# Ordering of the query-times-state matmuls against the chunk output in the delta-rule recurrence, with a semaphore exchanged

A Trainium2 kernel in raw Bass, reviewed for correctness before it was run.

## The reference

~~~python
import jax, jax.numpy as jnp
from jax import lax
import numpy as np
D_MODEL = 1024
BATCH = 1
SEQ = 512
DEPTH = 2
A_WIDTH = 512
A_GROUPS = 8
A_CHUNK = 128
B_HEADS = 8
B_NOPE = 64
B_ROPE = 32
B_VDIM = 64
B_QK = B_NOPE + B_ROPE
B_Q_LORA = 384
B_KV_LORA = 256
Q_BLOCK = 128
ROPE_BASE = 10000.0
C_HEADS = 8
C_DK = 64
C_DV = 64
C_CONV = 4
C_CHUNK = 64
C_QKV = C_HEADS * (2 * C_DK + C_DV)
C_Z = C_HEADS * C_DV
N_BRANCH = 3
BRANCH_WIDTH = 512
D_FF = 4 * D_MODEL
EPS = 1e-6
SPLIT_SIZES = (A_WIDTH, A_WIDTH, B_Q_LORA, B_KV_LORA, B_ROPE, C_QKV, C_Z, C_HEADS, C_HEADS, N_BRANCH * D_MODEL)
D_IN = 2 * A_WIDTH + B_Q_LORA + B_KV_LORA + B_ROPE + C_QKV + C_Z + 2 * C_HEADS + N_BRANCH * D_MODEL
kernel_name = "hybrid_gated_gmlp_mla_deltanet"
def rms_norm(x, g):
    xf = x.astype(jnp.float32)
    y = xf * lax.rsqrt(jnp.mean(xf * xf, axis=-1, keepdims=True) + EPS)
    return (y * g.astype(jnp.float32)).astype(x.dtype)
def l2_normalize(x):
    xf = x.astype(jnp.float32)
    return xf * lax.rsqrt(jnp.sum(xf * xf, axis=-1, keepdims=True) + EPS)
def rope_tables(positions):
    half = B_ROPE // 2
    inv_freq = 1.0 / (ROPE_BASE ** (jnp.arange(half, dtype=jnp.float32) / half))
    ang = positions.astype(jnp.float32)[..., None] * inv_freq
    return jnp.cos(ang)[:, :, None, :], jnp.sin(ang)[:, :, None, :]
def rope_tail(x, cos, sin):
    half = B_ROPE // 2
    x_pass = x[..., :B_NOPE]
    x1 = x[..., B_NOPE:B_NOPE + half].astype(jnp.float32)
    x2 = x[..., B_NOPE + half:].astype(jnp.float32)
    rot = jnp.concatenate([x1 * cos - x2 * sin, x1 * sin + x2 * cos], axis=-1)
    return jnp.concatenate([x_pass, rot.astype(x.dtype)], axis=-1)
def spatial_gating_branch(a_u, a_v, sgu_norm_g, w_s, b_s):
    b, s, _ = a_u.shape
    n = s // A_CHUNK
    u = jax.nn.gelu(a_u, approximate=False)
    v = rms_norm(jax.nn.gelu(a_v, approximate=False), sgu_norm_g)
    vg = v.reshape(b, n, A_CHUNK, A_GROUPS, A_WIDTH // A_GROUPS)
    tril = jnp.tril(jnp.ones((A_CHUNK, A_CHUNK), dtype=bool))
    w = jnp.where(tril[None], w_s, jnp.zeros_like(w_s))
    sv = jnp.einsum('gts,bnsgc->bntgc', w, vg) + b_s.T[:, :, None]
    return u * sv.reshape(b, s, A_WIDTH)
def causal_block_attention(q, k, v):
    b, s, h, dq = q.shape
    nb = s // Q_BLOCK
    qb = q.reshape(b, nb, Q_BLOCK, h, dq).transpose(1, 0, 2, 3, 4)
    key_pos = jnp.arange(s)
    scale = dq ** -0.5
    def one_block(args):
        q_blk, i = args
        q_pos = i * Q_BLOCK + jnp.arange(Q_BLOCK)
        sc = jnp.einsum('bqhd,bkhd->bhqk', q_blk, k, preferred_element_type=jnp.float32) * scale
        sc = jnp.where(key_pos[None, :] <= q_pos[:, None], sc, -jnp.inf)
        p = jax.nn.softmax(sc, axis=-1)
        return jnp.einsum('bhqk,bkhv->bqhv', p.astype(v.dtype), v)
    out = lax.map(one_block, (qb, jnp.arange(nb)))
    return out.transpose(1, 0, 2, 3, 4).reshape(b, s, h, v.shape[-1])
def mla_branch(q_lat, kv_lat, k_rope, cos, sin, q_lat_norm_g, w_q_up, kv_lat_norm_g, w_kv_up, q_norm_g, k_norm_g):
    b, s, _ = q_lat.shape
    q = (rms_norm(q_lat, q_lat_norm_g) @ w_q_up).reshape(b, s, B_HEADS, B_QK)
    kv = (rms_norm(kv_lat, kv_lat_norm_g) @ w_kv_up).reshape(b, s, B_HEADS, B_NOPE + B_VDIM)
    k_nope, v = kv[..., :B_NOPE], kv[..., B_NOPE:]
    k = jnp.concatenate([k_nope, jnp.broadcast_to(k_rope[:, :, None, :], (b, s, B_HEADS, B_ROPE))], axis=-1)
    q = rope_tail(rms_norm(q, q_norm_g), cos, sin)
    k = rope_tail(rms_norm(k, k_norm_g), cos, sin)
    o = causal_block_attention(q, k, v)
    return o.reshape(b, s, B_HEADS * B_VDIM)
def causal_depthwise_conv(x, w):
    c = x.shape[-1]
    return lax.conv_general_dilated(x, w[:, None, :].astype(x.dtype), window_strides=(1,),
                                    padding=[(C_CONV - 1, 0)], dimension_numbers=('NWC', 'WIO', 'NWC'),
                                    feature_group_count=c)
def chunked_gated_delta_rule(q, k, v, g, beta):
    b, s, h, dk = q.shape
    dv = v.shape[-1]
    n = s // C_CHUNK
    q = q * (dk ** -0.5)
    def chunk(x):
        return x.reshape(b, n, C_CHUNK, h, -1).transpose(0, 3, 1, 2, 4)
    qc, kc, vc = chunk(q), chunk(k), chunk(v)
    gc = jnp.cumsum(g.reshape(b, n, C_CHUNK, h).transpose(0, 3, 1, 2), axis=-1)
    bc = beta.reshape(b, n, C_CHUNK, h).transpose(0, 3, 1, 2)
    tril = jnp.tril(jnp.ones((C_CHUNK, C_CHUNK), dtype=bool))
    strict = jnp.tril(jnp.ones((C_CHUNK, C_CHUNK), dtype=bool), -1)
    diff = gc[..., :, None] - gc[..., None, :]
    decay = jnp.exp(jnp.where(tril, diff, -jnp.inf))
    k_beta = kc * bc[..., None]
    v_beta = vc * bc[..., None]
    lower = jnp.where(strict, jnp.einsum('bhncd,bhnsd->bhncs', k_beta, kc) * decay, 0.0)
    a_mat = lower + jnp.eye(C_CHUNK, dtype=lower.dtype)
    rhs = jnp.concatenate([v_beta, k_beta * jnp.exp(gc)[..., None]], axis=-1)
    sol = lax.linalg.triangular_solve(a_mat, rhs, left_side=True, lower=True, unit_diagonal=True)
    u, w = sol[..., :dv], sol[..., dv:]
    intra = jnp.where(tril, jnp.einsum('bhncd,bhnsd->bhncs', qc, kc) * decay, 0.0)
    xs = tuple(jnp.moveaxis(t, 2, 0) for t in (qc, kc, u, w, intra, gc))
    def step(state, inp):
        q_i, k_i, u_i, w_i, a_i, g_i = inp
        v_new = u_i - jnp.einsum('bhck,bhkv->bhcv', w_i, state)
        o = (jnp.einsum('bhck,bhkv->bhcv', q_i * jnp.exp(g_i)[..., None], state)
             + jnp.einsum('bhcs,bhsv->bhcv', a_i, v_new))
        g_last = g_i[..., -1]
        state = (state * jnp.exp(g_last)[..., None, None]
                 + jnp.einsum('bhck,bhcv->bhkv', k_i * jnp.exp(g_last[..., None] - g_i)[..., None], v_new))
        return state, o
    state0 = jnp.zeros((b, h, dk, dv), dtype=jnp.float32)
    _, o = lax.scan(step, state0, xs)
    return o.transpose(1, 0, 3, 2, 4).reshape(b, s, h, dv)
def gated_deltanet_branch(c_qkv, c_z, c_b, c_a, conv_w, a_log, dt_bias, o_norm_g):
    b, s, _ = c_qkv.shape
    qkv = jax.nn.silu(causal_depthwise_conv(c_qkv, conv_w))
    q, k, v = jnp.split(qkv, [C_HEADS * C_DK, 2 * C_HEADS * C_DK], axis=-1)
    q = l2_normalize(q.reshape(b, s, C_HEADS, C_DK))
    k = l2_normalize(k.reshape(b, s, C_HEADS, C_DK))
    v = v.reshape(b, s, C_HEADS, C_DV).astype(jnp.float32)
    beta = jax.nn.sigmoid(c_b.astype(jnp.float32))
    g = -jnp.exp(a_log.astype(jnp.float32)) * jax.nn.softplus(c_a.astype(jnp.float32) + dt_bias.astype(jnp.float32))
    o = chunked_gated_delta_rule(q, k, v, g, beta)
    o = rms_norm(o, o_norm_g) * jax.nn.silu(c_z.reshape(b, s, C_HEADS, C_DV).astype(jnp.float32))
    return o.reshape(b, s, C_HEADS * C_DV).astype(c_qkv.dtype)
def setup_inputs(seed: int = 0) -> dict:
    key = jax.random.key(seed)
    ks = jax.random.split(key, 24)
    f32 = jnp.float32
    def nrm(k, shape, scale):
        return jax.random.normal(k, shape, f32) * scale
    def gain(k, shape):
        return 1.0 + 0.02 * jax.random.normal(k, shape, f32)
    x = jax.random.normal(ks[0], (BATCH, SEQ, D_MODEL), f32)
    offset = jax.random.randint(ks[1], (BATCH, 1), 0, 4096, dtype=jnp.int32)
    positions = offset + jnp.arange(SEQ, dtype=jnp.int32)[None, :]
    dt = jnp.exp(jax.random.uniform(ks[15], (DEPTH, C_HEADS), f32) * (jnp.log(0.1) - jnp.log(0.001)) + jnp.log(0.001))
    return {
        "x": x,
        "positions": positions,
        "norm1_g": gain(ks[2], (DEPTH, D_MODEL)),
        "w_in": nrm(ks[3], (DEPTH, D_MODEL, D_IN), D_MODEL ** -0.5),
        "sgu_norm_g": gain(ks[4], (DEPTH, A_WIDTH)),
        "w_spatial": nrm(ks[5], (DEPTH, A_GROUPS, A_CHUNK, A_CHUNK), A_CHUNK ** -0.5),
        "b_spatial": gain(ks[6], (DEPTH, A_GROUPS, A_CHUNK)),
        "q_lat_norm_g": gain(ks[7], (DEPTH, B_Q_LORA)),
        "w_q_up": nrm(ks[8], (DEPTH, B_Q_LORA, B_HEADS * B_QK), B_Q_LORA ** -0.5),
        "kv_lat_norm_g": gain(ks[9], (DEPTH, B_KV_LORA)),
        "w_kv_up": nrm(ks[10], (DEPTH, B_KV_LORA, B_HEADS * (B_NOPE + B_VDIM)), B_KV_LORA ** -0.5),
        "q_norm_g": gain(ks[11], (DEPTH, B_QK)),
        "k_norm_g": gain(ks[12], (DEPTH, B_QK)),
        "conv_w": nrm(ks[13], (DEPTH, C_CONV, C_QKV), C_CONV ** -0.5),
        "a_log": jnp.log(jax.random.uniform(ks[14], (DEPTH, C_HEADS), f32, 1.0, 16.0)),
        "dt_bias": dt + jnp.log(-jnp.expm1(-dt)),
        "o_norm_g": gain(ks[16], (DEPTH, C_DV)),
        "w_branch": nrm(ks[17], (DEPTH, N_BRANCH, BRANCH_WIDTH, D_MODEL), BRANCH_WIDTH ** -0.5),
        "w_out": nrm(ks[18], (DEPTH, D_MODEL, D_MODEL), D_MODEL ** -0.5),
        "norm2_g": gain(ks[19], (DEPTH, D_MODEL)),
        "w_ff1": nrm(ks[20], (DEPTH, D_MODEL, D_FF), D_MODEL ** -0.5),
        "w_ff2": nrm(ks[21], (DEPTH, D_FF, D_MODEL), D_FF ** -0.5),
    }
def reference(x, positions, norm1_g, w_in, sgu_norm_g, w_spatial, b_spatial, q_lat_norm_g, w_q_up,
              kv_lat_norm_g, w_kv_up, q_norm_g, k_norm_g, conv_w, a_log, dt_bias, o_norm_g,
              w_branch, w_out, norm2_g, w_ff1, w_ff2):
    b, s, d = x.shape
    cos, sin = rope_tables(positions)
    split_points = [int(c) for c in np.cumsum(SPLIT_SIZES)[:-1]]
    for l in range(DEPTH):
        h = rms_norm(x, norm1_g[l])
        proj = h @ w_in[l]
        a_u, a_v, q_lat, kv_lat, k_rope, c_qkv, c_z, c_b, c_a, gates = jnp.split(proj, split_points, axis=-1)
        y_a = spatial_gating_branch(a_u, a_v, sgu_norm_g[l], w_spatial[l], b_spatial[l])
        y_b = mla_branch(q_lat, kv_lat, k_rope, cos, sin, q_lat_norm_g[l], w_q_up[l],
                         kv_lat_norm_g[l], w_kv_up[l], q_norm_g[l], k_norm_g[l])
        y_c = gated_deltanet_branch(c_qkv, c_z, c_b, c_a, conv_w[l], a_log[l], dt_bias[l], o_norm_g[l])
        branches = jnp.stack([y_a, y_b, y_c], axis=2)
        y = jnp.einsum('bsnc,ncd->bsnd', branches, w_branch[l])
        gate = jax.nn.sigmoid(gates.reshape(b, s, N_BRANCH, d))
        merged = jnp.einsum('bsnd,bsnd->bsd', gate, y)
        x = x + merged @ w_out[l]
        h2 = rms_norm(x, norm2_g[l])
        x = x + jnp.square(jax.nn.relu(h2 @ w_ff1[l])) @ w_ff2[l]
    return x
_drawn_inputs = setup_inputs
def setup_inputs(seed=0):
    import zlib
    import numpy as np
    out = dict(_drawn_inputs(seed))
    spreads = {}
    factors = {'norm1_g': 2.69,
     'sgu_norm_g': 8.0,
     'b_spatial': 6.48,
     'q_lat_norm_g': 8.0,
     'kv_lat_norm_g': 8.0,
     'q_norm_g': 8.0,
     'k_norm_g': 8.0,
     'o_norm_g': 6.561}
    for name, (base, spread) in spreads.items():
        noise = np.random.default_rng([zlib.crc32(name.encode()), seed]).standard_normal(out[name].shape)
        drawn = base * np.exp(spread * noise) if base else spread * noise
        out[name] = __import__('jax').numpy.asarray(drawn.astype(out[name].dtype))
    for name, factor in factors.items():
        out[name] = (out[name] * factor).astype(out[name].dtype)
    return out
~~~

## The kernel before

This version failed with a data race:

~~~text
PsumBankConflict: PSUM bank conflict (core 0): PE WRITE(ps) and the earlier PE WRITE(ps) both use PSUM bank 3, partitions 64-95, and nothing orders them: the earlier instruction is PE instruction #960 and engine PE is only synchronized with PE instructions through #956. PSUM collision: two Tensor Engine matmuls from different row tiles (stationary operands at SBUF partitions 0 and 64, tiling mode 64x64) write the same PSUM bank quadrant (partitions 64-127 and 64-127) without ordering. The PE array runs different row tiles of one tiling mode concurrently; on trn2 this is NRT error 1004 (PSUM_COLLISION) at 4 or more fp32 columns per matmul and silently wrong sums at 1-2 columns. Order the two with a semaphore wait, or put them on different banks. (neuron-cc's scheduler fences such pairs, in a pass concourse does not run; Tile serializes the accesses to each PSUM bank.)
Prior Instruction I-1245 :  PE Matmult out=[dt.float32@ps_set+263872:[[4096, 64], [1, 64]]] in=[dt.float32@state_set+192:[[256, 64], [1, 64]], dt.float32@kqe_set+3264:[[4096, 64], [1, 64]]] start_tensor_calc=False stop_tensor_calc=False tile_size=(64, 64) tile_position=(0, 64) 
Current Instruction I-1255 :  PE Matmult out=[dt.float32@ps_set+263680:[[4096, 64], [1, 64]]] in=[dt.float32@vnew_set+33024:[[512, 64], [1, 64]], dt.float32@gated_set+262656:[[4096, 64], [1, 64]]] start_tensor_calc=False stop_tensor_calc=False tile_size=(64, 64) tile_position=(64, 64) 
~~~

Parts that the change does not touch are left out, as marked.

~~~python
from contextlib import ExitStack
import numpy as np
import concourse.bass as bass
from concourse import mybir
F32 = mybir.dt.float32
F32R = mybir.dt.float32r
I32 = mybir.dt.int32
BF16 = mybir.dt.bfloat16
ALU = mybir.AluOpType
ACT = mybir.ActivationFunctionType
AX = mybir.AxisListType
P = 128
DEPTH = 2
SEQ = 512
D = 1024
TT = SEQ // P
KD = D // P
A_WIDTH, A_GROUPS = 512, 8
HEADS = 8
PAIRS = HEADS // 2
NOPE, ROPE, VDIM = 64, 32, 64
QK = NOPE + ROPE
Q_LORA, KV_LORA = 384, 256
CHUNK, CDIM = 64, 64
CHUNKS = SEQ // CHUNK
CONV = 4
FF = 4 * D
EPS = 1e-6
ROPE_BASE = 10000.0
NEG = -1.0e30
A_U, A_V = 0, 512
Q_LAT = 1024
KV_LAT = Q_LAT + Q_LORA
K_ROPE = KV_LAT + KV_LORA
C_Q = K_ROPE + ROPE
C_K, C_V = C_Q + 512, C_Q + 1024
C_Z = C_Q + 1536
C_B = C_Z + 512
C_A = C_B + HEADS
GATES = C_A + HEADS
D_IN = GATES + 3 * D
MISC_A, MISC_B, MISC_ROPE = 0, 32, 64
def chains(step):
    return [(par, step - par) for par in range(2) if 0 <= step - par < CHUNKS]
TILES = (
# ... lines 46 to 52 left out
TILE_NO = {t: n for n, t in enumerate(TILES)}
# ... lines 54 to 67 left out
UNITS = unit_order()
UNIT_NO = {u: n for n, u in enumerate(UNITS)}
U = len(UNITS)
UCOLS = 1024
RAW, RING = 2, 4
FF0 = UNIT_NO[("ff1", 0)]
assert U % RING == 0 and FF0 % RING == 0
CST = {}
_at = 0
for _name, _n in (("ident", P), ("incl", P), ("ind", PAIRS * 8), ("block", P), ("ones", P), ("causal", P), ("tril", P),
                  ("freq", ROPE // 2), ("pair", PAIRS * P), ("sel", HEADS * P), ("strict", P), ("level", 6 * P), ("reset", SEQ)):
    CST[_name] = (_at, _at + _n)
    _at += _n
NCST = _at
NCST_F32 = CST["pair"][0]
LOW, STACK = 32, 32 + HEADS
FRONT, BACK = 1920, 304
PRM = {}
_at = 0
for _name, _n in (("g1", KD), ("g2", KD), ("sgu", 4), ("qlat", 3), ("kvlat", 2), ("onorm", 1), ("conv", 12 * CONV),
                  ("qg", ROPE), ("kg", ROPE), ("qgt", 1), ("kgt", 1), ("alog", 1), ("dt", 1), ("bsp", P), ("wsp", A_GROUPS * P)):
    PRM[_name] = (_at, _at + _n)
    _at += _n
NPRM = _at
ROUND = 1.5 * 2.0 ** 23
TWO_PI = (6.28125, 8117 * 2.0 ** -22, 2 * np.pi - 6.28125 - 8117 * 2.0 ** -22)
ROPE_STEPS = 16
class Steps:
    def __init__(self):
        self.n = 0
    def next(self):
        self.n += 1
        return self.n
class PerLayer:
    unit_split = U; unit_done = U
    x_stored = 16; prm_loaded = 16; x_loaded = 16
    h_lo = 16; x_copied = 16; sq_ready = 16; acc_step = 14; stat_summed = 2; rl_done = 2; rstd_ready = 2
    act_tile = 12; csq_ready = 8; csq_summed = 8
    soft_abs = 1; soft_ln = 1; soft_done = 1; decay_rows = 1; g_turned = 1; g_token = 1; cum_done = 1; ln_done = 1; egl_done = 1
    weights_done = 1; rows_split = 1; a_turned = 1; c_turned = 1; b_turned = 1; a_rows = 1; c_rows = 1; bsplit_ready = 1; token_done = 1
    expo_done = 8; decay_done = 8; gram_done = 8; gated_done = 8; k_turned = 4; v_turned = 4; tok_scaled = 8
    qk_bcast = 8; qk_exp = 8; kqe_done = 8
    lanes_in = 1; lanes_zero = 1; lanes_set = 1; inv_step = 62; inv_placed = 3
    lower_done = 4; lower_copied = 4; corner_done = 4; corner_placed = 4
    state_zero = 1; ws_done = 8; r_ready = 8; tr_done = 9; vnew_done = 9; supd_done = 8; sdec_done = 7; state_done = 8; o_done = 9; o_copied = 9
    osq_ready = 4; osum_ready = 4; o_root = 4; oinv_ready = 4; on_done = 4; o_token_turned = 4
    z_scaled = 4; z_ready = 4; oval_ready = 4; bval_ready = 4; b_hi = 10; b_lo = 10
    gate_scaled = 24; y_read = 24; m_ready = 8; m_hi = 8; m_lo = 8
    lsq_ready = 5; lsq_step = 5; lln_done = 2; linv_ready = 2; lat_val = 5; lat_hi = 5; lat_lo = 5; kr_turned = 1; kr_copied = 1; kr_placed = 1
    up_done = 12; up_copied = 16; rope_tables = 1; qkss_ready = 2; qk_root = 2; qkr_ready = 2; qk_scaled = 1; rope_first = 3; rope_second = 3; rope_high = 3; qk_ready = 3; qk_turned = 8
    qk_copied_a = 6; qk_copied_v = 2
    score_done = 32; row_max = 32; max_done = 32; prob_done = 32; pT_done = 32; pT_copied = 32; pv_done = 16
    pinv_ready = 4; inv_spread = 4; inv_copied = 4; ob_ready = 4
    av_ready = 4; asq_ready = 4; asq_step = 4; ainv_ready = 1; au_ready = 4; av_scaled = 4; av_turned = 4; vtok_ready = 4
    wsp_masked = 1; wsp_turned = 2; wsp_copied = 2; sv_done = 4
    sums_full = 30; x_added = 40; relu_done = 32; f_hi = 32; f_lo = 32; fsq_step = 32
    bank_read = 27
def hybrid_trunk(nc, stream, params, x, positions, constants, out):
    with ExitStack() as ctx:
        def sb(name, shape, dt=F32):
            return ctx.enter_context(nc.sbuf_tensor(name, shape, dt))
        def sem(name):
            return ctx.enter_context(nc.semaphore(name))
        identb, causalb = sb("identb", [P, P], BF16), sb("causalb", [P, P], BF16)
        krope, trig = sb("krope", [P, TT, ROPE]), sb("trig", [P, 2, TT, ROPE // 2])
        sb("front", [P, (FRONT - 1536) // 4])
        hHi, hLo = sb("hHi", [P, KD, SEQ], F32R), sb("hLo", [P, KD, SEQ], F32R)
        wraw = sb("wraw", [P, RAW, UCOLS])
        wHi, wLo = sb("wHi", [P, RING, UCOLS], F32R), sb("wLo", [P, RING, UCOLS], F32R)
        cst, prm = sb("cst", [P, NCST_F32]), sb("prm", [P, NPRM])
        identr, inclr = sb("identr", [P, P], F32R), sb("inclr", [P, CHUNK], F32R)
        headr, pairr = sb("headr", [P, HEADS, P], F32R), sb("pairr", [P, 2, PAIRS, P], F32R)
        posi, posf = sb("posi", [P, TT], I32), sb("posf", [P, TT])
        epsb, epsb64, epsqk = sb("epsb", [P, 1]), sb("epsb64", [P, 1]), sb("epsqk", [P, 1])
        rstdT = sb("rstdT", [P, SEQ])
        token = sb("token", [P, 2, TT, HEADS])
        eglb, expa = sb("eglb", [P, PAIRS, CHUNKS + 1]), sb("expa", [HEADS, 1])
        sgn = sb("sgn", [STACK, 1])
        slope, tri = sb("slope", [STACK, 1]), sb("tri", [P, P])
# ... lines 147 to 151 left out
        def at(kib, name, shape, dt=F32):
            with ExitStack() as below:
                if kib:
                    below.enter_context(nc.sbuf_tensor(f"below_{name}", [P, kib * 256], F32))
                return below.enter_context(nc.sbuf_tensor(name, shape, dt))
# ... lines 157 to 176 left out
        r, vnew = at(56, "r", [P, PAIRS, 64]), at(58, "vnew", [P, 2, PAIRS, 64])
        state, sdec = at(88, "state", [P, PAIRS, 64]), at(90, "sdec", [P, PAIRS, 64])
        o_tm, osq = at(16, "o_tm", [P, TT, 512]), at(84, "osq", tile2)
        szz, oval = at(104, "szz", [P, 4, SEQ]), at(8, "oval", [P, 4, SEQ])
# ... lines 181 to 194 left out
        fLo = [at(80, "fLo0", [P, 8, SEQ], F32R), at(48, "fLo1", [P, 8, SEQ], F32R)]
        relu = at(96, "relu", tile2)
        ps = ctx.enter_context(nc.psum_tensor("ps", [P, 8, 512], F32))
        def c(name, i=0, n=None, parts=P):
            a, b = CST[name]
            return cst[0:parts, a + i * (n or 0):(a + (i + 1) * n if n else b)]
        def p(name, i=None, parts=P):
            a, b = PRM[name]
            return prm[0:parts, a:b] if i is None else prm[0:parts, a + i:a + i + 1]
        ident = c("ident")
        const_zero, tri_done = sem("const_zero"), sem("tri_done")
        ident_in, tables_in, consts_done = sem("ident_in"), sem("tables_in"), sem("consts_done")
        x_in, x_turned = [sem(f"x{part}_in") for part in range(4)], sem("x_turned")
        rope_step, trig_done = sem("rope_step"), sem("trig_done")
        raw_loaded = [sem(f"raw{slot}_loaded") for slot in range(RAW)]
        unit_high = sem("unit_high")
        split_begun = sem("split_begun")
        unit_split, unit_done = sem("unit_split"), sem("unit_done")
        x_stored, prm_loaded, x_loaded = sem("x_stored"), sem("prm_loaded"), sem("x_loaded")
        h_lo, x_copied, sq_ready = sem("h_lo"), sem("x_copied"), sem("sq_ready")
        acc_step, stat_summed, rl_done, rstd_ready = sem("acc_step"), sem("stat_summed"), sem("rl_done"), sem("rstd_ready")
        act_tile, csq_ready, csq_summed = sem("act_tile"), sem("csq_ready"), sem("csq_summed")
        soft_abs, soft_ln, soft_done, cum_done = sem("soft_abs"), sem("soft_ln"), sem("soft_done"), sem("cum_done")
        decay_rows, g_turned, g_token, ln_done = sem("decay_rows"), sem("g_turned"), sem("g_token"), sem("ln_done")
        egl_done, weights_done, rows_split = sem("egl_done"), sem("weights_done"), sem("rows_split")
        a_turned, c_turned, b_turned = sem("a_turned"), sem("c_turned"), sem("b_turned")
        a_rows, c_rows, bsplit_ready, token_done = sem("a_rows"), sem("c_rows"), sem("bsplit_ready"), sem("token_done")
        expo_done, decay_done, gram_done, gated_done = sem("expo_done"), sem("decay_done"), sem("gram_done"), sem("gated_done")
        k_turned, v_turned, tok_scaled = sem("k_turned"), sem("v_turned"), sem("tok_scaled")
        qk_bcast, qk_exp, kqe_done = sem("qk_bcast"), sem("qk_exp"), sem("kqe_done")
        lanes_in, lanes_zero, lanes_set = sem("lanes_in"), sem("lanes_zero"), sem("lanes_set")
        inv_step, inv_placed = sem("inv_step"), sem("inv_placed")
        lower_done, lower_copied, corner_done = sem("lower_done"), sem("lower_copied"), sem("corner_done")
        corner_placed = sem("corner_placed")
        state_zero, ws_done, r_ready, tr_done = sem("state_zero"), sem("ws_done"), sem("r_ready"), sem("tr_done")
        vnew_done, supd_done, sdec_done, state_done = sem("vnew_done"), sem("supd_done"), sem("sdec_done"), sem("state_done")
        o_done, o_copied = sem("o_done"), sem("o_copied")
        osq_ready, osum_ready, o_root, oinv_ready = sem("osq_ready"), sem("osum_ready"), sem("o_root"), sem("oinv_ready")
        on_done, o_token_turned = sem("on_done"), sem("o_token_turned")
        z_scaled, gate_scaled = sem("z_scaled"), sem("gate_scaled")
        z_ready, oval_ready, bval_ready = sem("z_ready"), sem("oval_ready"), sem("bval_ready")
        b_hi, b_lo = sem("b_hi"), sem("b_lo")
        y_read, m_ready, m_hi, m_lo = sem("y_read"), sem("m_ready"), sem("m_hi"), sem("m_lo")
        lsq_ready, lsq_step, linv_ready, lat_val = sem("lsq_ready"), sem("lsq_step"), sem("linv_ready"), sem("lat_val")
        lln_done = sem("lln_done")
        lat_hi, lat_lo, kr_turned, kr_copied = sem("lat_hi"), sem("lat_lo"), sem("kr_turned"), sem("kr_copied")
        kr_placed = sem("kr_placed")
        rope_tables, qk_scaled, row_max_done = sem("rope_tables"), sem("qk_scaled"), sem("row_max_done")
        rope_first, rope_high, rope_second = sem("rope_first"), sem("rope_high"), sem("rope_second")
        up_done, up_copied, qkss_ready = sem("up_done"), sem("up_copied"), sem("qkss_ready")
        qk_root = sem("qk_root")
        qkr_ready, qk_ready, qk_turned, qk_copied_a = sem("qkr_ready"), sem("qk_ready"), sem("qk_turned"), sem("qk_copied_a")
        qk_copied_v = sem("qk_copied_v")
        score_done, max_done, prob_done, pT_done = sem("score_done"), sem("max_done"), sem("prob_done"), sem("pT_done")
        pT_copied, pv_done, pinv_ready = sem("pT_copied"), sem("pv_done"), sem("pinv_ready")
        inv_spread, inv_copied, ob_ready = sem("inv_spread"), sem("inv_copied"), sem("ob_ready")
        asq_ready, asq_step, ainv_ready, av_scaled = sem("asq_ready"), sem("asq_step"), sem("ainv_ready"), sem("av_scaled")
        au_ready, av_ready = sem("au_ready"), sem("av_ready")
        av_turned, vtok_ready, wsp_masked, wsp_turned = sem("av_turned"), sem("vtok_ready"), sem("wsp_masked"), sem("wsp_turned")
        wsp_copied, sv_done = sem("wsp_copied"), sem("sv_done")
        sums_full, x_added, relu_done = sem("sums_full"), sem("x_added"), sem("relu_done")
        f_hi, f_lo, fsq_step = sem("f_hi"), sem("f_lo"), sem("fsq_step")
        out_turned, ost_copied, out_stored = sem("out_turned"), sem("ost_copied"), sem("out_stored")
        vector_step, scalar_step = sem("vector_step"), sem("scalar_step")
        bank_read = [sem(f"bank_read{bank}") for bank in range(2)]
        per = PerLayer
        def bank_of(n):
            return ps[:, n % 2]
        def output_bank(i):
# ... lines 264 to 304 left out
        def _(pe):
            pe.wait_ge(ident_in, 16)
            for layer in range(DEPTH):
# ... lines 308 to 350 left out
                def turn_out(d):
# ... lines 352 to 356 left out
                    last.then_inc(out_turned, 1)
                def project(tile, steps=range(KD)):
                    n, u = TILE_NO[tile], UNIT_NO[tile]
                    if steps[0] == 0:
                        if n >= 2:
                            pe.wait_ge(bank_read[n % 2], layer * per.bank_read + n // 2)
                        pe.wait_ge(unit_split, layer * per.unit_split + u + 1)
                    slot = u % RING
                    for k in steps:
                        if n == 0:
                            pe.wait_ge(h_lo, layer * per.h_lo + k + 1)
                        last = passes(bank_of(n), (wHi, wLo), np.s_[:, slot, k * P:(k + 1) * P], (hHi, hLo), np.s_[:, k], k == 0, k == KD - 1)
                    if steps[-1] == KD - 1:
                        last.then_inc(unit_done, 1)
                def sum_squares(i):
# ... lines 372 to 484 left out
                def recur(step):
# ... lines 486 to 490 left out
                    else:
                        pe.wait_ge(state_done, layer * per.state_done + step)
                        for j in range(PAIRS):
                            for par, m in both:
                                if m:
                                    last = mm(S(2)[hs(m), j * 64:j * 64 + 64], kqe[cs(par), j, m // 2, m % 2, 0], state[cs(par), j], start=True, stop=True)
                        last.then_inc(ws_done, 1)
                        if step < CHUNKS:
                            project(("av", 1), range(step, step + 1))
                        else:
                            turn_delta_output(0)
                        pe.wait_ge(r_ready, layer * per.r_ready + step)
                    for j in range(PAIRS):
                        for par, m in both:
                            h = 2 * j + par
                            last = mm(S(2)[hs(m), 256 + j * 64:256 + j * 64 + 64], gated[hs(m), m // 2, 0, h],
                                      r[hs(m), j] if m else rhsv[hs(m), 0, h * 64:h * 64 + 64], start=True, stop=True)
                    last.then_inc(tr_done, 1)
                    if step == 0:
                        project(("av", 1), range(0, 1))
                    if step == 1:
                        pe.wait_ge(corner_placed, layer * per.corner_placed + 4)
                    if step >= 2:
                        pe.wait_ge(o_copied, layer * per.o_copied + step - 1)
                    for j in range(PAIRS):
                        for par, m in both:
                            if m:
                                mm(S(step % 2)[hs(m), j * 64:j * 64 + 64], kqe[cs(par), j, m // 2, m % 2, 1], state[cs(par), j],
                                   start=j == 0, stop=False, skip_group_check=True)
                    pe.wait_ge(vnew_done, layer * per.vnew_done + step + 1)
                    if step < CHUNKS:
                        for j in range(PAIRS):
                            for par, m in both:
                                if m < CHUNKS - 1:
                                    h = 2 * j + par
                                    last = mm(S(3)[cs(par), j * 64:j * 64 + 64], kend[hs(m), m // 2, h * 64:h * 64 + 64], vnew[hs(m), step % 2, j],
                                              start=True, stop=True)
                        last.then_inc(supd_done, 1)
                    if step == 0:
                        pe.wait_ge(corner_placed, layer * per.corner_placed + 4)
                    chunk_output(step)
                def chunk_output(step):
                    for j in range(PAIRS):
                        for par, m in chains(step):
                            hs = np.s_[64 * (m % 2):64 * (m % 2) + 64]
                            last = mm(S(step % 2)[hs, j * 64:j * 64 + 64], gated[hs, m // 2, 1, 2 * j + par], vnew[hs, step % 2, j],
                                      start=m == 0 and j == 0, stop=j == PAIRS - 1, skip_group_check=True)
                    last.then_inc(o_done, 1)
                def turn_delta_output(tt):
                    pe.wait_ge(on_done, layer * per.on_done + tt + 1)
                    if tt >= 2:
                        pe.wait_ge(oval_ready, layer * per.oval_ready + tt - 1)
                    for j in range(PAIRS):
                        last = nc.tensor.transpose(S(4 + tt % 2)[:, j * P:(j + 1) * P], o_tm[:, tt, j * P:(j + 1) * P], ident)
                    last.then_inc(o_token_turned, 1)
                def branch_out(br, first, beside=None):
                    for d2 in range(4):
                        if d2 == 0 and first == 0:
                            project((f"gate{br}", 0), range(0, 2))
                            turn_delta_output(2)
                            project((f"gate{br}", 0), range(2, 6))
                            turn_delta_output(3)
                            project((f"gate{br}", 0), range(6, KD))
                        else:
                            project((f"gate{br}", 2 * d2))
                        if d2 == 0 and first == 1:
                            sum_av()
                        project((f"gate{br}", 2 * d2 + 1))
                        if d2 == 0:
                            pe.wait_ge(b_lo, layer * per.b_lo + (2, 6, 10)[first])
                        u = UNIT_NO[(f"y{br}", d2)]
                        slot = u % RING
                        pe.wait_ge(unit_split, layer * per.unit_split + u + 1)
                        for i in range(2):
                            n = 8 * first + 2 * d2 + i
# ... lines 566 to 800 left out
        def _(act):
# ... lines 802 to 838 left out
            nc.scalar.copy(causalb[:], c("causal")).then_inc(consts_done, 1)
            steps = Steps()
            for layer in range(DEPTH):
                f = nc.scalar.activation
                def S(n):
                    return ps[:, 2 + n]
                def inverse_root(o, i, scale):
                    f(o, i, ACT.Ln, bias=epsb[0:o.shape[0]], scale=scale).then_inc(scalar_step, 1)
                    act.wait_ge(scalar_step, steps.next())
                    return f(o, o, ACT.Exp, scale=-0.5)
                def branch_gates(br, first, after=None):
# ... lines 850 to 886 left out
                for i in range(9):
                    if i == 1:
                        act.wait_ge(soft_abs, layer * per.soft_abs + 1)
                        f(arow[0:STACK], arow[0:STACK], ACT.Exp, scale=-1.0).then_inc(scalar_step, 1)
                        act.wait_ge(scalar_step, steps.next())
                        f(expa[:], p("alog", parts=HEADS), ACT.Exp)
                        f(arow[0:STACK], arow[0:STACK], ACT.Ln, bias=1.0).then_inc(soft_ln, 1)
# ... lines 894 to 971 left out
                def square_o(tt):
                    act.wait_ge(o_copied, layer * per.o_copied + 2 * tt + 3)
                    if tt >= 2:
                        act.wait_ge(osum_ready, layer * per.osum_ready + tt - 1)
# ... lines 976 to 979 left out
                def copy_output(step):
                    act.wait_ge(o_done, layer * per.o_done + step + 1)
                    for par, m in chains(step):
                        rows = np.s_[64 * (m % 2):64 * (m % 2) + 64]
                        ins = nc.scalar.copy(o_tm[rows, m // 2].rearrange("p (j q v) -> p j q v", j=PAIRS, q=2)[:, :, par],
                                             S(step % 2)[rows, 0:256].rearrange("p (j v) -> p j v", j=PAIRS))
                    ins.then_inc(o_copied, 1)
                    if step and step % 2 == 0:
                        square_o(step // 2 - 1)
                nc.scalar.preload_act_table(ACT.Sqrt)
                for step in range(CHUNKS + 1):
                    rows = np.s_[0:64] if step == 0 else np.s_[64:128] if step == CHUNKS else np.s_[0:128]
                    act.wait_ge(tr_done, layer * per.tr_done + step + 1)
                    nc.scalar.copy(vnew[rows, step % 2].rearrange("p j v -> p (j v)"), S(2)[rows, 256:512]).then_inc(vnew_done, 1)
                    if step in (4, 6, 8):
                        root_o((step - 4) // 2)
# ... lines 996 to 1128 left out
        def _(dve):
            turns, steps = Steps(), Steps()
            nc.vector.memset(headr[:].bitcast(F32), 0.0)
            nc.vector.memset(pairr[:].bitcast(F32), 0.0).then_inc(const_zero, 1)
# ... lines 1133 to 1166 left out
            def zero_rows():
                nc.vector.memset(rowsr[:].bitcast(F32), 0.0)
                nc.vector.memset(bsplit[:].bitcast(F32), 0.0)
                nc.vector.memset(absplit[:].bitcast(F32), 0.0)
                nc.vector.memset(gone[:], 0.0).then_inc(vector_step, 1)
                dve.wait_ge(vector_step, steps.next())
            def rotation_angles(n):
                if n == 0:
                    dve.wait_ge(tables_in, 64)
                    nc.vector.tensor_copy(posf[:], posi[:]).then_inc(rope_step, 1)
                    dve.wait_ge(rope_step, turns.next())
                ang = [gy[:, n, 0:TT * 16].rearrange("p (t r) -> p t r", t=TT) for n in range(2)]
                cyc = gy[:, 0, TT * 16:2 * TT * 16].rearrange("p (t r) -> p t r", t=TT)
                nc.vector.tensor_tensor(ang[n], posf[:].unsqueeze(2).broadcast_to([P, TT, 16]),
                                                   c("freq").unsqueeze(1).broadcast_to([P, TT, 16]), ALU.mult).then_inc(rope_step, 1)
                dve.wait_ge(rope_step, turns.next())
                nc.vector.tensor_scalar(cyc, ang[n], float(1 / (2 * np.pi)), 0.25 * n, ALU.mult, ALU.add).then_inc(rope_step, 1)
                dve.wait_ge(rope_step, turns.next())
                nc.vector.tensor_scalar(cyc, cyc, ROUND, -ROUND, ALU.add, ALU.add).then_inc(rope_step, 1)
                dve.wait_ge(rope_step, turns.next())
                for part in TWO_PI:
                    nc.vector.scalar_tensor_tensor(ang[n], cyc, -part, ang[n], ALU.mult, ALU.add).then_inc(rope_step, 1)
                    dve.wait_ge(rope_step, turns.next())
                if n:
                    nc.vector.tensor_scalar(ang[n], ang[n], float(np.pi / 2), None, ALU.add).then_inc(rope_step, 1)
                    dve.wait_ge(rope_step, turns.next())
                nc.vector.tensor_scalar(trig[:, n], ang[n], 3.1415925, -3.1415925, ALU.min, ALU.max).then_inc(rope_step, 1)
                dve.wait_ge(rope_step, turns.next())
                assert n == 0 or turns.n == ROPE_STEPS, turns.n
            zero_rows()
# ... lines 1197 to 1199 left out
            for layer in range(DEPTH):
# ... lines 1201 to 1238 left out
                dve.wait_ge(rstd_ready, layer * per.rstd_ready + 1)
                stt(xrow[0:STACK], b0[0:STACK], sgn[:], rstdT[0:STACK], ALU.mult, ALU.mult).then_inc(vector_step, 1)
                rows = np.s_[MISC_ROPE:MISC_ROPE + ROPE]
                tt_(krT[:], b0[rows], rstdT[rows], ALU.mult).then_inc(bank_read[TILE_NO[("misc", 0)] % 2], 1)
                dve.wait_ge(vector_step, steps.next())
                ts_(xrow[0:HEADS], xrow[0:HEADS], p("dt", parts=HEADS), None, ALU.add).then_inc(vector_step, 1)
                dve.wait_ge(vector_step, steps.next())
                def conv(i):
                    name, j = ("k", "q", "v")[i // 4], i % 4
                    w0 = ({"q": 0, "k": 4, "v": 8}[name] + j) * CONV
                    src, dst = bank_of(TILE_NO[(name, j)]), convd[:, i % 2]
                    scaled(src, (name, j)).then_inc(vector_step, 1)
                    dve.wait_ge(vector_step, steps.next())
                    if i >= 2:
                        dve.wait_ge(act_tile, layer * per.act_tile + i - 1)
                    ts_(dst, src, p("conv", w0 + 3), None, ALU.mult).then_inc(vector_step, 1)
                    dve.wait_ge(vector_step, steps.next())
                    for back in range(1, CONV):
                        ins = stt(dst[:, back:], src[:, 0:SEQ - back], p("conv", w0 + 3 - back), dst[:, back:], ALU.mult, ALU.add)
                        if back < CONV - 1:
                            ins.then_inc(vector_step, 1)
                            dve.wait_ge(vector_step, steps.next())
                    ins.then_inc(bank_read[TILE_NO[(name, j)] % 2], 1)
                by_head = lambda t: t.rearrange("p (h c) -> p h c", h=HEADS)
# ... lines 1263 to 1300 left out
                stt(abc[:, 1], lnkq[:, 1], -0.5, gsum, ALU.mult, ALU.add)
                stt(abc[:, 0], lnkq[:, 0], -0.5, gsum, ALU.mult, ALU.add).then_inc(vector_step, 1)
                dve.wait_ge(vector_step, steps.next())
                tt_(late[:], abc[:, 2], glast, ALU.add).then_inc(weights_done, 1)
                tt_(abc[:, 0], abc[:, 0], gtok[:, :, LOW:STACK], ALU.add).then_inc(vector_step, 1)
                dve.wait_ge(vector_step, steps.next())
                nc.vector.tensor_copy(absplit[:, :, :, 0:HEADS], abc[:]).then_inc(vector_step, 1)
                dve.wait_ge(vector_step, steps.next())
                tt_(absplit[:, :, :, LOW:STACK], abc[:], absplit[:, :, :, 0:HEADS].bitcast(F32), ALU.subtract).then_inc(rows_split, 1)
                conv(9)
# ... lines 1311 to 1346 left out
                take_lat(1)
                dve.wait_ge(lanes_in, layer * per.lanes_in + 1)
                dve.wait_ge(lanes_set, layer * per.lanes_set + 1)
                for k in range(31):
                    part = outer[:, 0:(k + 1) * (31 - k)].rearrange("p (j i) -> p j i", j=k + 1)
                    tt_(part, xt[:, 0:k + 1, k:k + 1].broadcast_to([P, k + 1, 31 - k]),
                        lanes[:, k:k + 1, k + 1:].broadcast_to([P, k + 1, 31 - k]), ALU.mult).then_inc(inv_step, 1)
                    dve.wait_ge(inv_step, layer * per.inv_step + 2 * k + 1)
                    tt_(xt[:, 0:k + 1, k + 1:], xt[:, 0:k + 1, k + 1:], part, ALU.subtract).then_inc(inv_step, 1)
                    dve.wait_ge(inv_step, layer * per.inv_step + 2 * k + 2)
                    if k == 4:
                        token_rows(1)
                        take_lat(2)
                    if k == 11:
                        token_rows(2)
                        take_lat(3)
                    if k == 17:
                        token_rows(3)
                        take_lat(4)
                    if k == 22:
                        scale_z(0)
                for g in (0, 2):
                    rows = np.s_[32 * g:32 * g + 32]
                    ins = nc.vector.transpose(upper[rows].transpose([0, 2, 1]), xt[rows])
                ins.then_inc(inv_placed, 1)
                scale_z(1)
                for g in (1, 3, 0, 2):
                    rows = np.s_[32 * g:32 * g + 32]
                    ins = nc.vector.transpose(heads_of(g, 0).rearrange("p t h s -> p s t h"), xt[rows].transpose([0, 2, 1]))
                    if g % 2 == 0:
                        ins.then_inc(inv_placed, 1)
                    if g == 3:
                        scale_z(2)
                scale_z(3)
                nc.vector.memset(state[64:128], 0.0).then_inc(state_zero, 1)
                take(avT[:, 0], ("av", 0))
                def sum_o(tt):
                    dve.wait_ge(osq_ready, layer * per.osq_ready + tt + 1)
                    nc.vector.reduce_sum(ostat[:, tt], by_head(osq[:, tt % 2]), AX.X).then_inc(osum_ready, 1)
                def scale_o(tt):
                    dve.wait_ge(o_root, layer * per.o_root + tt + 1)
                    nc.vector.reciprocal(ostat[:, tt], ostat[:, tt]).then_inc(oinv_ready, 1)
                    dve.wait_ge(oinv_ready, layer * per.oinv_ready + tt + 1)
                    tt_(by_head(o_tm[:, tt]), by_head(o_tm[:, tt]), ostat[:, tt].unsqueeze(2).broadcast_to([P, HEADS, 64]), ALU.mult).then_inc(on_done, 1)
                def gate_o(tt):
                    dve.wait_ge(o_token_turned, layer * per.o_token_turned + tt + 1)
                    ts = np.s_[:, :, tt * P:(tt + 1) * P]
                    stt(oval[ts], S(4 + tt % 2).rearrange("p (j n) -> p j n", j=PAIRS), p("onorm", 0), szz[ts], ALU.mult, ALU.mult).then_inc(oval_ready, 1)
                def split_o(part, done):
                    dve.wait_ge(b_hi, layer * per.b_hi + done)
                    tt_(bLo[part], oval[part], bHi[part].bitcast(F32), ALU.subtract).then_inc(b_lo, 1)
                dve.wait_ge(z_ready, layer * per.z_ready + 4)
                dve.wait_ge(state_zero, layer * per.state_zero + 1)
                by_pair = lambda t: t.rearrange("p (j v) -> p j v", j=PAIRS)
                for step in range(CHUNKS + 1):
                    if step:
                        dve.wait_ge(ws_done, layer * per.ws_done + step)
                        for par, m in chains(step):
                            if m:
                                hs = np.s_[64 * (m % 2):64 * (m % 2) + 64]
                                ins = tt_(r[hs], rhsv[hs, m // 2].rearrange("p (j q v) -> p j q v", j=PAIRS, q=2)[:, :, par],
                                          by_pair(S(2)[hs, 0:256]), ALU.subtract)
                        ins.then_inc(r_ready, 1)
                    if 0 < step < CHUNKS:
                        dve.wait_ge(state_done, layer * per.state_done + step)
                        tt_(sdec[:], state[:], eglb[:, :, step:step + 1].broadcast_to([P, PAIRS, 64]), ALU.mult).then_inc(sdec_done, 1)
                    if step in (3, 5, 7):
                        sum_o((step - 3) // 2)
                    if step in (6, 8):
                        scale_o((step - 6) // 2)
                    if step == CHUNKS:
                        gate_o(0)
                    else:
                        dve.wait_ge(supd_done, layer * per.supd_done + step + 1)
                        if step:
                            rows = np.s_[64:128] if step == CHUNKS - 1 else np.s_[0:128]
                            dve.wait_ge(sdec_done, layer * per.sdec_done + step)
                            tt_(state[rows], sdec[rows], by_pair(S(3)[rows, 0:256]), ALU.add).then_inc(state_done, 1)
                        else:
                            nc.vector.tensor_copy(state[0:64], by_pair(S(3)[0:64, 0:256])).then_inc(state_done, 1)
                take(avT[:, 1], ("av", 1))
                scale_o(2)
                gate_o(1)
                sum_o(3)
                take(avT[:, 2], ("av", 2))
                gate_o(2)
                scale_o(3)
# ... lines 1434 to 1481 left out
                square = S(4)[:, 256:384].rearrange("p (t r) -> p t r", t=TT)
                tt_(square, krope[:], krope[:], ALU.mult).then_inc(vector_step, 1)
                dve.wait_ge(vector_step, steps.next())
                nc.vector.reduce_sum(krsum[:], square, AX.X).then_inc(vector_step, 1)
                for half in range(2):
                    dve.wait_ge(up_copied, layer * per.up_copied + 4 * half + 4)
                    ins = sum_heads(1, half, NOPE)
                ins.then_inc(vector_step, 1)
                steps.next()
                dve.wait_ge(vector_step, steps.next())
                tt_(by_heads(headstat[:, 1]), by_heads(headstat[:, 1]), krsum[:].unsqueeze(2).broadcast_to([P, TT, HEADS]), ALU.add
                    ).then_inc(qkss_ready, 1)
# ... lines 1494 to 1562 left out
                tt_(p("wsp").rearrange("p (g n) -> p g n", g=8), p("wsp").rearrange("p (g n) -> p g n", g=8),
                                       c("tril").unsqueeze(1).broadcast_to([P, 8, P]), ALU.mult).then_inc(wsp_masked, 1)
                nc.vector.memset(biasr[:].bitcast(F32), 0.0).then_inc(vector_step, 1)
                dve.wait_ge(vector_step, steps.next())
                nc.vector.tensor_copy(biasr[0:HEADS], p("bsp", parts=HEADS)).then_inc(vector_step, 1)
                dve.wait_ge(vector_step, steps.next())
                tt_(biasr[LOW:LOW + HEADS], p("bsp", parts=HEADS), biasr[0:HEADS].bitcast(F32), ALU.subtract)
                dve.wait_ge(ainv_ready, layer * per.ainv_ready + 1)
# ... lines 1571 to 1697 left out
def kernel(x, positions, norm1_g, w_in, sgu_norm_g, w_spatial, b_spatial, q_lat_norm_g, w_q_up,
# ... lines 1699 to 1712 left out
    args = [nc.dram_tensor(n, v.shape, mybir.dt.from_np(v.dtype), kind="ExternalInput").ap() for n, v in arrays.items()]
    out = nc.dram_tensor("out", (SEQ, D), F32, kind="ExternalOutput").ap()
# ... lines 1715 to 1718 left out
~~~

## The change

In the odd recurrence steps the query-times-state matmuls and the chunk-output matmuls accumulate into the same partitions of one PSUM bank from different row tiles of the PE array, and the build before had nothing that ordered the two groups. The change introduces `query_done` and makes the tensor engine wait on it before `chunk_output(step)` for every step after the first. To keep the number of semaphores unchanged, `state_zero` is dropped. The vector engine's memset of the upper half of `state` is now ordered by the existing `vector_step` counter, with the wait directly after the memset.

~~~diff
--- before.py
+++ after.py
@@ -108,9 +108,9 @@
     expo_done = 8; decay_done = 8; gram_done = 8; gated_done = 8; k_turned = 4; v_turned = 4; tok_scaled = 8
     qk_bcast = 8; qk_exp = 8; kqe_done = 8
     lanes_in = 1; lanes_zero = 1; lanes_set = 1; inv_step = 62; inv_placed = 3
     lower_done = 4; lower_copied = 4; corner_done = 4; corner_placed = 4
-    state_zero = 1; ws_done = 8; r_ready = 8; tr_done = 9; vnew_done = 9; supd_done = 8; sdec_done = 7; state_done = 8; o_done = 9; o_copied = 9
+    query_done = 8; ws_done = 8; r_ready = 8; tr_done = 9; vnew_done = 9; supd_done = 8; sdec_done = 7; state_done = 8; o_done = 9; o_copied = 9
     osq_ready = 4; osum_ready = 4; o_root = 4; oinv_ready = 4; on_done = 4; o_token_turned = 4
     z_scaled = 4; z_ready = 4; oval_ready = 4; bval_ready = 4; b_hi = 10; b_lo = 10
     gate_scaled = 24; y_read = 24; m_ready = 8; m_hi = 8; m_lo = 8
     lsq_ready = 5; lsq_step = 5; lln_done = 2; linv_ready = 2; lat_val = 5; lat_hi = 5; lat_lo = 5; kr_turned = 1; kr_copied = 1; kr_placed = 1
@@ -225,9 +225,9 @@
         lanes_in, lanes_zero, lanes_set = sem("lanes_in"), sem("lanes_zero"), sem("lanes_set")
         inv_step, inv_placed = sem("inv_step"), sem("inv_placed")
         lower_done, lower_copied, corner_done = sem("lower_done"), sem("lower_copied"), sem("corner_done")
         corner_placed = sem("corner_placed")
-        state_zero, ws_done, r_ready, tr_done = sem("state_zero"), sem("ws_done"), sem("r_ready"), sem("tr_done")
+        query_done, ws_done, r_ready, tr_done = sem("query_done"), sem("ws_done"), sem("r_ready"), sem("tr_done")
         vnew_done, supd_done, sdec_done, state_done = sem("vnew_done"), sem("supd_done"), sem("sdec_done"), sem("state_done")
         o_done, o_copied = sem("o_done"), sem("o_copied")
         osq_ready, osum_ready, o_root, oinv_ready = sem("osq_ready"), sem("osum_ready"), sem("o_root"), sem("oinv_ready")
         on_done, o_token_turned = sem("on_done"), sem("o_token_turned")
@@ -527,8 +527,10 @@
                                               start=True, stop=True)
                         last.then_inc(supd_done, 1)
                     if step == 0:
                         pe.wait_ge(corner_placed, layer * per.corner_placed + 4)
+                    else:
+                        pe.wait_ge(query_done, layer * per.query_done + step)
                     chunk_output(step)
                 def chunk_output(step):
                     for j in range(PAIRS):
                         for par, m in chains(step):
@@ -1377,9 +1379,10 @@
                         ins.then_inc(inv_placed, 1)
                     if g == 3:
                         scale_z(2)
                 scale_z(3)
-                nc.vector.memset(state[64:128], 0.0).then_inc(state_zero, 1)
+                nc.vector.memset(state[64:128], 0.0).then_inc(vector_step, 1)
+                dve.wait_ge(vector_step, steps.next())
                 take(avT[:, 0], ("av", 0))
                 def sum_o(tt):
                     dve.wait_ge(osq_ready, layer * per.osq_ready + tt + 1)
                     nc.vector.reduce_sum(ostat[:, tt], by_head(osq[:, tt % 2]), AX.X).then_inc(osum_ready, 1)
@@ -1395,9 +1398,8 @@
                 def split_o(part, done):
                     dve.wait_ge(b_hi, layer * per.b_hi + done)
                     tt_(bLo[part], oval[part], bHi[part].bitcast(F32), ALU.subtract).then_inc(b_lo, 1)
                 dve.wait_ge(z_ready, layer * per.z_ready + 4)
-                dve.wait_ge(state_zero, layer * per.state_zero + 1)
                 by_pair = lambda t: t.rearrange("p (j v) -> p j v", j=PAIRS)
                 for step in range(CHUNKS + 1):
                     if step:
                         dve.wait_ge(ws_done, layer * per.ws_done + step)
~~~

## The check

The check is the build for the chip, then a run in the instruction-level simulator with its race detector on. The run must end, and the outputs must be finite and agree with the reference within bounds. The ways it can end:

A. it passes
B. a data race: two accesses to the same memory (SBUF, PSUM or DRAM) that nothing orders, a PSUM bank conflict among them
C. a semaphore race: a wait that different increments can meet, or an increment or clear that is not ordered with a wait and can change what the wait sees
D. deadlock or hang: instructions wait on each other for ever, whether the build finds the cycle, the simulator stops, or the run times out
E. NaN or inf turns up in an output or on the way
F. wrong values: finite, but they differ from the reference by more than the check allows
G. a read of memory that was never written or still holds another tile's data, or an access out of bounds
H. the build refuses the kernel: no space, an operand or instruction that the hardware rules do not allow, or a check of the builder such as low-precision accumulation
I. the chip stops the program with an error

## The review, before the run

**The conflict being addressed.** The reported pair is in step 1, bank 3, which is `S(1)`. The query matmul for chain (0,1) has its stationary operand at partition 0 and writes partitions 64-127. `chunk_output(1)` for the same chain has `gated[hs, ...]` and `vnew[hs, ...]` at partition 64 and writes the same partitions. The Trainium skill's PSUM page says that different row tiles may not access one bank at the same time and that software must order them. A completion semaphore on the last query matmul, with a PE wait before `chunk_output`, is the right remedy.

**The new wait and its increments.** This is the place that deserves the least trust.
- The wait is `pe.wait_ge(query_done, layer * per.query_done + step)`, reached at steps 1 to 8. In layer 0 it needs 1, 2, ..., 8. `query_done = 8` in `PerLayer` matches one increment per step.
- The increment should sit on the query loop: `mm(S(step % 2)[hs(m), j * 64:j * 64 + 64], kqe[...], state[cs(par), j], start=j == 0, stop=False, skip_group_check=True)`. That call keeps no result and carries no `.then_inc`. The diff does not touch those lines.
- The next line is still `pe.wait_ge(vnew_done, ...)`. The `last` used afterwards belongs to the state-update loop and increments `supd_done`.
- The other hunks only declare the semaphore, add its per-layer count and rework the memset. The hunk offsets (+2 after the PE hunk, +3 after the memset hunk) leave no room for an extra line elsewhere.
- Left-out code is unchanged. It cannot increment the semaphore, because the name did not exist before this change.

So `query_done` stays at 0.

**Trip by trip.**
1. Step 0 takes the `corner_placed` branch, runs `chunk_output(0)` and increments `o_done` to 1.
2. In step 1 PE issues the state product (`ws_done` 1), the triangular product (`tr_done` 2), four query matmuls (only chain (0,1) has nonzero m) and the state update (`supd_done` 2). It then waits for `query_done >= 1`.
3. DVE finishes step 1 with `state_done` 2, enters step 2 and waits for `ws_done >= 2`, which needs PE.
4. ACT copies `vnew` for step 1 and can copy output 0, then needs `o_done` 2 or `tr_done` 3, both from PE.

No other engine increments `query_done`, so nothing releases PE.

**Can another fault come first?** The earlier build reached the first matmul of `chunk_output(1)` before its report, and that matmul now lies behind the blocked wait. The PE stream before it is unchanged. While PE is stuck, the DVE update of `state` is behind `supd_done`, which sits on a PE matmul after the query reads. The rewrite of `S(2)` between the state product and the triangular product is ordered through `ws_done` and `r_ready`. No new overlap appears.

**The memset change.** `nc.vector.memset(state[64:128], 0.0).then_inc(vector_step, 1)` is followed at once by `dve.wait_ge(vector_step, steps.next())`. That is one increment and one `next()`, so the running count stays aligned in both layers. The zeros are first read by DVE in `sdec` at step 1, after that wait. PE reads a chain's `state` only when m is nonzero, so it never needs the zeros. In the visible code `state_zero` was used only on DVE, and both uses are removed. A leftover reference in hidden code would stop the build, but none is likely.

**Shapes, space, numerics.** Operand shapes, dtypes and PSUM accumulation flags are untouched. The semaphore count is unchanged, one out and one in. Numerics are never reached.

Chances: A 1%, B 2%, C 1%, D 93%, E 0.5%, F 0.5%, G 0.5%, H 1%, I 0.5%.

Forecast: D

## The result

The version deadlocked.

~~~text
DeadlockException: Deadlock detected!
simulate(): machine quiescent with 55 timeline(s) still parked — deadlock:
  core 0 I-10569: parked on SemWait { wait: SyncWait { sync_type: semaphore, id: 176, ant_name: Some("o_done"), wait_mode: sem_ge_imm, wait_value: Some(2), wait_reg: None }, receive_overhead_ns: 8 }
  core 0 I-10570: parked on DeviceAcquire { device: Engine { engine: Activation, component: WAIT_STAGE }, role: OTHER, parts: DeviceParts { mask: 65535, mode: 0 } }
  core 0 I-10572: parked on DeviceAcquire { device: Engine { engine: Activation, component: WAIT_STAGE }, role: OTHER, parts: DeviceParts { mask: 65535, mode: 0 } }
  core 0 I-10574: parked on DeviceAcquire { device: Engine { engine: Activation, component: WAIT_STAGE }, role: OTHER, parts: DeviceParts { mask: 65535, mode: 0 } }
  core 0 I-10575: parked on DeviceAcquire { device: Engine { engine: Activation, component: WAIT_STAGE }, role: OTHER, parts: DeviceParts { mask: 65535, mode: 0 } }
  core 0 I-10577: parked on DeviceAcquire { device: Engine { engine: Activation, component: WAIT_STAGE }, role: OTHER, parts: DeviceParts { mask: 65535, mode: 0 } }
  core 0 I-10579: parked on DeviceAcquire { device: Engine { engine: Activation, component: WAIT_STAGE }, role: OTHER, parts: DeviceParts { mask: 65535, mode: 0 } }
  core 0 I-10581: parked on DeviceAcquire { device: Engine { engine: Activation, component: WAIT_STAGE }, role: OTHER, parts: DeviceParts { mask: 65535, mode: 0 } }
  core 0 I-10582: parked on DeviceAcquire { device: Engine { engine: Activation, component: WAIT_STAGE }, role: OTHER, parts: DeviceParts { mask: 65535, mode: 0 } }
  core 0 I-10589: parked on DeviceAcquire { device: Engine { engine: Activation, component: ISSUE_QUEUE }, role: OTHER, parts: DeviceParts { mask: 65535, mode: 0 } }
  core 0 I-12275: parked on SemWait { wait: SyncWait { sync_type: semaphore, id: 169, ant_name: Some("ws_done"), wait_mode: sem_ge_imm, wait_value: Some(2), wait_reg: None }, receive_overhead_ns: 7 }
  core 0 I-12276: parked on DeviceAcquire { device: Engine { engine: DVE, component: WAIT_STAGE }, role: OTHER, parts: DeviceParts { mask: 65535, mode: 0 } }
  core 0 I-12278: parked on DeviceAcquire { device: Engine { engine: DVE, component: WAIT_STAGE }, role: OTHER, parts: DeviceParts { mask: 65535, mode: 0 } }
  core 0 I-12280: parked on DeviceAcquire { device: Engine { engine: DVE, component: WAIT_STAGE }, role: OTHER, parts: DeviceParts { mask: 65535, mode: 0 } }
  core 0 I-1256: parked on Device
~~~

## The repair

A later version passed the same check. Against the failing version:

~~~diff
--- before.py
+++ after.py
@@ -509,20 +509,22 @@
                     if step == 0:
                         project(("av", 1), range(0, 1))
                     if step == 1:
                         pe.wait_ge(corner_placed, layer * per.corner_placed + 4)
                     if step >= 2:
                         pe.wait_ge(o_copied, layer * per.o_copied + step - 1)
                     for j in range(PAIRS):
                         for par, m in both:
                             if m:
-                                mm(S(step % 2)[hs(m), j * 64:j * 64 + 64], kqe[cs(par), j, m // 2, m % 2, 1], state[cs(par), j],
-                                   start=j == 0, stop=False, skip_group_check=True)
+                                last = mm(S(step % 2)[hs(m), j * 64:j * 64 + 64], kqe[cs(par), j, m // 2, m % 2, 1], state[cs(par), j],
+                                          start=j == 0, stop=False, skip_group_check=True)
+                    if step:
+                        last.then_inc(query_done, 1)
                     pe.wait_ge(vnew_done, layer * per.vnew_done + step + 1)
                     if step < CHUNKS:
                         for j in range(PAIRS):
                             for par, m in both:
                                 if m < CHUNKS - 1:
                                     h = 2 * j + par
                                     last = mm(S(3)[cs(par), j * 64:j * 64 + 64], kend[hs(m), m // 2, h * 64:h * 64 + 64], vnew[hs(m), step % 2, j],
                                               start=True, stop=True)
                         last.then_inc(supd_done, 1)
~~~

## Why

**The fault.** The change added a wait on `query_done` without any increment of it. The wait is `pe.wait_ge(query_done, layer * per.query_done + step)`, taken in `recur` at every step except 0. The instructions that should signal it are the query matmuls `mm(S(step % 2)[hs(m), j * 64:j * 64 + 64], kqe[cs(par), j, m // 2, m % 2, 1], state[cs(par), j], ...)`. They stayed as before: the result is not kept and there is no `.then_inc`. The other hunks only declare the name, give it 8 per layer and rework the memset. Left-out code cannot raise a semaphore whose name is new, so `query_done` stays at 0 and the first wait, in layer 0 at step 1, needs 1.

**From the fault to the message.** In code order, step 1 of `recur` on PE runs:
1. the state product (`ws_done` 1)
2. the triangular product (`tr_done` 2)
3. the query matmuls
4. the state update (`supd_done` 2)
5. the `query_done` wait
6. `chunk_output(1)`, whose last matmul raises `o_done` to 2

The state product of step 2, which raises `ws_done` to 2, comes in the next step.

Two parked waits are shown in full.
- The activation engine waits for `o_done` 2. In `copy_output` the value is `layer * per.o_done + step + 1` with 9 per layer, so 2 means layer 0, step 1. Its holder is the end of `chunk_output(1)`, behind the blocked PE wait.
- The vector engine waits for `ws_done` 2, which is layer 0, step 2. Its holder is PE's next step, also behind that wait.

These two waits bracket PE. To reach its `ws_done` wait at step 2, the vector engine must first have passed its step 1 wait for `supd_done` 2. PE had therefore issued the step 1 state update. `o_done` never reached 2, so `chunk_output(1)` never finished. The only wait in the source between those two points is the one on `query_done`. This is not a cycle of engines: PE waits for an increment that no instruction makes, and the other two wait for PE.

**The repair.** It binds the matmul with `last = mm(...)` and adds `if step: last.then_inc(query_done, 1)`. Both are needed, because without the binding `last` would still name the last matmul of the triangular product. Steps 1 to 8 then give eight increments per layer, which matches `query_done = 8` and, in layer 0, the waited values 1 to 8.

The guard `if step` matches the count. At step 0 the only chain is (0, 0), so there is no query matmul, and the wait is not taken either. One increment on the last matmul covers the group, because the Trainium skill's TensorE page says matmuls complete in program order. The repeated matmul arguments are only re-indented.

**Cure or silence.** It is a cure of both failures. The increment ends the deadlock. The wait, now met only after the query matmuls finish, orders them before `chunk_output`. That is the pair in the earlier bank conflict: prior output offset 263872 is column 192 of bank 3, the query matmul of `j` 3, and current offset 263680 is column 0, the first matmul of `chunk_output(1)`. The later version passed the check, race detector included.

The move of the memset from `state_zero` to `vector_step` has nothing to do with the deadlock, and the repair leaves it alone.

**Not settled.** The dump breaks off at `core 0 I-1256: parked on Device`, so PE's own semaphore wait is not seen. It is inferred from the bracket and from the missing increment.

## On a chip

It would hang on a chip too, since the tensor engine would wait for a semaphore value that no instruction in the program produces (not run). This rests on the code and on the Trainium skill's page on debugging hangs, which lists unsatisfiable semaphore waits among the causes of a kernel-level hang.

## The review in hindsight

The review was right. The deciding step was to look for the producer of the new semaphore: "That call keeps no result and carries no `.then_inc`. The diff does not touch those lines." It then closed the other places an increment could hide. It checked the hunk offsets, noted that the later `last` belongs to the state-update loop, and saw that left-out code cannot use a name that did not exist.

Its trip-by-trip trace matches the dump. It had the vector engine stop at `ws_done >= 2` and the activation engine at `o_done` 2 or `tr_done` 3; the dump shows the first of these two. It also checked that the earlier bank conflict could not be reported first, because `chunk_output(1)` lies behind the blocked wait.

## What to carry to other kernels

When a change adds a semaphore, find the line that increments it before judging the wait, and count increments per layer against the largest value waited for. A declaration and a correct per-layer count do not show that anything signals. If the signal is meant to sit on the last instruction of a loop, check that the loop keeps its result, that the result is bound on every trip that signals, and that trips in which the loop issues nothing neither signal nor wait. In a deadlock dump, the values that the other engines wait for can bracket the blocked instruction even when its own line is missing.
